# A change to a kernel

A Trainium2 kernel in raw Bass. Each change is traced through the code before it is run; then its result is given, and at the end why.

## The inputs

From the reference program:

~~~python
D_MODEL = 1024
BATCH = 1
SEQ = 512
DEPTH = 1
CHUNK = 64
SUB_CHUNK = 16
HG_DK = 128
HG_HEADS = D_MODEL // HG_DK
HG_DV = D_MODEL // HG_HEADS
HG_FD = HG_HEADS * HG_DK
HG_DI = HG_HEADS * HG_DV
LB_TAIL_LOGIT = 2.0
GM_BLOCK = 128
GM_WIDTH = D_MODEL
GM_GROUPS = 8
GM_CG = GM_WIDTH // GM_GROUPS
D_FF = -(-8 * D_MODEL // (3 * 256)) * 256
IN_WIDTH = 2 * HG_FD + 2 * HG_DI + 2 * GM_WIDTH + 2 * D_MODEL
IN_SPLITS = (HG_FD, 2 * HG_FD, 2 * HG_FD + HG_DI, 2 * HG_FD + 2 * HG_DI,
             2 * HG_FD + 2 * HG_DI + GM_WIDTH, 2 * HG_FD + 2 * HG_DI + 2 * GM_WIDTH,
             2 * HG_FD + 2 * HG_DI + 2 * GM_WIDTH + D_MODEL)
DEEPNORM_ALPHA = (2.0 * DEPTH) ** 0.25
DEEPNORM_BETA = (8.0 * DEPTH) ** -0.25
LN_EPS = 1e-5
RMS_EPS = 1e-6
_first_inputs = first_inputs
_narrow_inputs = first_inputs
DEPTH_2 = 2
HEAD_DIM = 64
ATTN_Q_HEADS = 8
ATTN_KV_HEADS = 2
ATTN_GROUP = ATTN_Q_HEADS // ATTN_KV_HEADS
ATTN_WIDTH = ATTN_Q_HEADS * HEAD_DIM
WINDOW = 128
def setup_inputs(seed=0):
    out = dict(first_inputs(seed))
    for name, value in second_inputs(seed + 1).items():
        if name != "x":
            out[name + "_2"] = value
    return out
def setup_inputs(seed=0):
    import zlib
    import numpy as np
    out = dict(_drawn_inputs(seed))
    spreads = {}
    factors = {'norm1_g_2': 5.833,
     'attn_q_norm_g_2': 200.0,
     'attn_k_norm_g_2': 200.0,
     'attn_sinks_2': 64.0,
     'rwkv_w2_2': 64.0,
     'rwkv_a0_2': 8.0,
     'rwkv_k_k_2': 200.0,
     'rwkv_k_a_2': 8.0,
     'rwkv_lnx_g_2': 200.0,
     'rwkv_lnx_b_2': 200.0,
     'norm2_g_2': 29.341}
    for name, (base, spread) in spreads.items():
        noise = np.random.default_rng([zlib.crc32(name.encode()), seed]).standard_normal(out[name].shape)
        drawn = base * np.exp(spread * noise) if base else spread * noise
        out[name] = jnp.asarray(drawn.astype(out[name].dtype))
    for name, factor in factors.items():
        out[name] = (out[name] * factor).astype(out[name].dtype)
    return out
~~~

## The kernel

This version passes the check below. Parts that the changes do not touch are left out, as marked.

~~~python
from contextlib import ExitStack
import numpy as np
import concourse.bass as bass
from concourse import mybir
F32, F32R = mybir.dt.float32, mybir.dt.float32r
ALU, ACT, AX = mybir.AluOpType, mybir.ActivationFunctionType, mybir.AxisListType
P = 128
T = 512
D = 1024
DT = D // P
FF = 2816
FT = FF // P
# ... lines 13 to 17 left out
BLK = 128
NBLK = T // BLK
PAIRS = 4
ALPHA = 2.0 ** 0.25
RWKV_DECAY = float(np.exp(np.float32(-0.5)))
KB = 256
# ... lines 24 to 30 left out
    at, out = 0, {}
# ... lines 32 to 35 left out
CONST, N_CONST = columns([("ident", 128), ("ones", 128), ("blk1", 128), ("chunk_start", T), ("upper", 64), ("incl", 64),
                          ("lower0", 64), ("level", 6 * 64), ("band", 256),
                          ("dup", 256), ("cd", 4), ("eps", 4)])
TABLE, N_TABLE = columns([("cos", T), ("sin", T), ("dmat", 8 * 128), ("xi", 4 * 128), ("zeta", 4 * 128), ("rot", 128)])
PAR1, N_PAR1 = columns([("c", 8), ("b_ada", 48), ("lb0", 8), ("lb1", 8), ("hg_w", 1), ("gm_w", 8), ("gm_b", 8),
                        ("b_gate", 16), ("ln1_w", 8), ("ln1_b", 8), ("ln2_w", 8), ("ln2_b", 8)])
PAR2, N_PAR2 = columns([("norm1", 8), ("norm2", 8), ("qg", 1), ("kg", 1), ("sinks", 8), ("mu", 14), ("w0", 4), ("a0", 4),
                        ("k_k", 4), ("k_a", 4), ("r_k", 4), ("ln_g", 4), ("ln_b", 4)])
MASKED = -1.0e30
HG = {"ks": 76, "state": 84, "val_t": 88, "kdec_t": 90, "k": 32, "lf": 34, "cum": 36, "qs": 38, "e1": 40, "qi": 42,
      "kdec": 104.5, "st": 106.5, "val": 34, "o": 38, "sq": 32, "rstd": 36}
RP = {"rn": 0, "kk": 8, "kb": 10, "cs": 40, "cx": 42, "ei": 84, "ex": 86, "e": 92, "rk": 94}
# ... lines 48 to 54 stand in the diff
    with ctx:
        def sb(name, cols, dt=F32):
            return ctx.enter_context(nc.sbuf_tensor(name, [P, cols], dt))
        sems = {}
        def sem(name):
            if name not in sems:
                sems[name] = ctx.enter_context(nc.semaphore(name))
            return sems[name]
        FILL = 8 * 128
        w_raw = sb("w_raw", 2 * FILL)
# ... lines 65 to 70 stand in the diff
        par1 = sb("par1", N_PAR1)
        par2 = sb("par2", LAYERS * N_PAR2)
        mod = sb("mod", 48)
        cond = sb("cond", 8)
        lbs = sb("lbs", 16)
        lbt = sb("lbt", 32)
        small = sb("small", 64)
        arena = sb("arena", int(ARENA_KB * KB))
# ... lines 79 to 84 stand in the diff
            if isinstance(at, int):
                return arena[:, lo + at:lo + at + n]
            return arena[:, bass.ds(lo + at, n)]
        def tile(t, n, at):
            return t[:, at:at + n] if isinstance(at, int) else t[:, bass.ds(at, n)]
        def C(name, n, at=0):
            return tile(con, n, CONST[name] + at)
        def TB(name, n, at=0):
            return A(92, n, TABLE[name] + at)
        def P1(name, at=0, n=1):
            return tile(par1, n, PAR1[name] + at)
        def P2(l, name, at=0, n=1):
            return tile(par2, n, l * N_PAR2 + PAR2[name] + at)
        def bank(b, n=512, at=0):
# ... lines 99 to 105 stand in the diff
            return ap.unsqueeze(1).broadcast_to([ap.shape[0], n, ap.shape[1]])
        def each(ap, n):
            return ap.unsqueeze(2).broadcast_to([ap.shape[0], ap.shape[1], n])
        w_loaded = [sem(f"w_loaded{s}") for s in range(2)]
# ... lines 110 to 121 left out
        def _(sp):
# ... lines 123 to 126 left out
            for k in range(2):
                sp.dma_start(A(16 * k, 16 * KB), dram["w_ada"][k]).then_inc(sem(f"ada_in{k}"), 16)
            for f in range(2):
                sp.dma_start(w_raw[:, f * FILL:(f + 1) * FILL], dram["fills"][f]).then_inc(w_loaded[f], 16)
            with sp.Fori(0, 5) as i:
                for k in range(2):
                    sp.wait_ge(sem("ada_used"), 2 * i + k + 1)
                    sp.dma_start(A(16 * k, 16 * KB),
                                 dram["w_ada"][bass.ds(2 * i + k + 2, 1)].rearrange("a p n -> (a p) n")).then_inc(sem(f"ada_in{k}"), 16)
            with sp.Fori(0, FILLS // 2 - 1) as i:
                for s in range(2):
                    sp.wait_ge(lo_ready, 2 * i + s + 1)
                    sp.dma_start(w_raw[:, s * FILL:(s + 1) * FILL],
                                 dram["fills"][bass.ds(2 * i + s + 2, 1)].rearrange("a p n -> (a p) n")).then_inc(w_loaded[s], 16)
# ... lines 141 to 145 left out
        def _(pool):
# ... lines 147 to 158 left out
            with pool.Fori(0, LAYERS) as l:
                f0 = l * FILLS_L + FILLS_1
                lo_parts(f0 + 3, 16)
                pool.wait_ge(sem("rp_done"), l * PAIRS + PAIRS)
# ... lines 163 to 176 left out
        def _(pe):
            mm = nc.tensor.matmul
# ... lines 179 to 235 left out
            def transposes(b, src, n=4):
                for k in range(n):
                    ins = nc.tensor.transpose(bank(b, 128, 128 * k), src(k), C("ident", 128))
                return ins
# ... lines 240 to 252 left out
            with pe.Fori(0, HEADS) as h:
# ... lines 254 to 276 left out
                mm(bank(6), C("ones", 128), hg("sq", T), start=True, stop=True).then_inc(sem("hg_var"), 1)
# ... lines 278 to 306 left out
            with pe.Fori(0, LAYERS) as l:
# ... lines 308 to 316 left out
                for n in range(4):
                    mm(bank(n), A(88, 128, 128 * n)[0:64], A(16, T, 12 * T)[0:64], start=True, stop=True).then_inc(sem("rw_lora"), 1)
                pe.wait_ge(sem("rp_mx"), l + 1)
                for n in range(4):
                    mm(bank(4 + n), A(88, 128, 128 * n)[64:128], A(16, T, 12 * T)[64:128], start=True, stop=True).then_inc(sem("rw_lora"), 1)
                for n in range(4):
                    pe.wait_ge(sem("rw_lev"), 12 * l + n + 1)
                    mm(bank(n), A(88, 128, 512 + 128 * n), A(16, T, 13 * T), start=True, stop=True).then_inc(sem("rw_lora"), 1)
                with pe.Fori(0, PAIRS) as p:
                    pe.wait_ge(sem("rp_rk"), 4 * l + p + 1)
                    mm(bank(5), C("blk1", 128), rp("rk", T), start=True, stop=True).then_inc(sem("rp_bn"), 1)
                with pe.Fori(0, NCH) as c:
# ... lines 329 to 373 left out
                    product(5, ("a", "state"), ("ak", "v_t")).then_inc(sem("rc_w"), 1)
# ... lines 375 to 380 left out
                    for p in pairs:
                        y = bank(7, 64, 64 * p)
                        mm(y, bd("state", p), r(p), start=True, stop=False)
                        mm(y, bd("us", p), rc("rbk", 64, 128 * p), start=False, stop=False)
                        ins = mm(y, bd("v_t", p), rc("rbk", 64, 128 * p + 64), start=False, stop=True)
                    ins.then_inc(sem("rc_y"), 1)
                    product(4, ("b_t", "us"), ("k_t", "v_t")).then_inc(sem("rc_n"), 1)
                pe.wait_ge(sem("rc_st"), (l + 1) * (NCH + 1))
                for h in range(2):
                    for p in (2 * h, 2 * h + 1):
                        ins = mm(bank(4 + p), C("blk1", 128), A(84, T, p * T), start=True, stop=True)
                    ins.then_inc(sem("ro_m"), 1)
                all_out(c0 + 12)
                for h in range(2):
                    pe.wait_ge(sem("ro_s"), 2 * l + h + 1)
                    for p in (2 * h, 2 * h + 1):
                        ins = mm(bank(p), C("blk1", 128), A(100, T, p * T), start=True, stop=True)
# ... lines 398 to 402 left out
                mm(bank(4), C("blk1", 128), at("sq", T), start=True, stop=True).then_inc(sem("ak_ss"), 1)
                transposes(5, lambda k: A(14, 128, 128 * k)).then_inc(sem("av_tr"), 1)
                pe.wait_ge(sem("ak_n"), l + 1)
                for j in range(2):
                    ins = mm(bank(6 + j), C("dup", 128, 128 * j), at("kn", T), start=True, stop=True)
# ... lines 408 to 463 stand in the diff
                gemm(f0 + 72, c0 + 21, 8, ready=sem("mix_lo"), value=8 * l + 16)
                mean_of_squares(2 * l + 1, "rms", lambda t: A(16, T, t * T))
                gemm(f0 + 80, c0 + 23, 44, ready=sem("rms_x"), value=8 * l + 8)
                gemm2816(f0 + 124, c0 + 34, l * FT + 2 * FT)
        @block.scalar
        def _(act):
            fn = nc.scalar.activation
            def hi(f, j):
# ... lines 472 to 474 left out
                fn(w_hi[:, s * FILL:(s + 1) * FILL], w_raw[:, (s % 2) * FILL:(s % 2 + 1) * FILL], ACT.Copy).then_inc(hi_ready, 1)
            def gemm(f, c, n, take=None):
                with act.Fori(0, n // 4) as i:
# ... lines 478 to 485 left out
            def gemm2816(f):
                with act.Fori(0, 2) as i:
# ... lines 488 to 491 left out
            def rstd(name, b, scale, eps, out_ap, done):
                fn(out_ap, bank(b), ACT.Ln, scale=scale, bias=C("eps", 1, eps))
                nc.scalar.drain()
                fn(out_ap, out_ap, ACT.Exp, scale=-0.5).then_inc(sem(done), 1)
            def norm_tail(n, name, eps):
                act.wait_ge(sem(name + "_var"), n + 1)
                rstd(name, 5, 1.0 / D, eps, A(34), name + "_rstd")
            def norm_hi(n, name):
                for q in range(4):
                    act.wait_ge(sem(name + "_u"), 4 * n + q + 1)
                    fn(XH[:, 2 * q * T:(2 * q + 2) * T], A(0, 2 * T, 2 * q * T), ACT.Copy).then_inc(sem(name + "_hi"), 1)
            def layer_norm(n, xc, sq):
                ln_exp_tables()
                for q in range(4):
                    act.wait_ge(sem("ln_xc"), 4 * n + q + 1)
                    fn(sq(2 * q), xc(2 * q), ACT.Square).then_inc(sem("ln_sq"), 1)
                norm_tail(n, "ln", 0)
            def ffn(f, c, n0):
                act.preload_act_table(ACT.Silu)
                with act.Fori(0, FT // 2) as i:
                    for j in range(4):
# ... lines 513 to 515 left out
                        else:
                            act.wait_ge(chunk_out[j], quarter(c) + i + 1)
                            fn(HH[:, bass.ds((2 * i + j // 2) * T, T)], A(105, T, j // 2 * T), ACT.Copy).then_inc(sem("ffn_hi"), 1)
# ... lines 519 to 522 left out
            def first_hi(f):
                act.wait_ge(w_loaded[f % 2], 16 * (f // 2) + 16)
                fn(w_hi[:, f * FILL:(f + 1) * FILL], w_raw[:, (f % 2) * FILL:(f % 2 + 1) * FILL], ACT.Copy).then_inc(hi_ready, 1)
# ... lines 526 to 541 left out
            with act.Fori(0, HEADS) as h:
# ... lines 543 to 556 left out
                fn(hg("val_t", T), bank(5), ACT.Copy).then_inc(sem("hg_tm"), 1)
                act.wait_ge(sem("hg_o"), h + 1)
                fn(hg("sq", T), bank(5), ACT.Square).then_inc(sem("hg_sq"), 1)
# ... lines 560 to 562 left out
                fn(HH[:, bass.ds(h * T, T)], hg("o", T), ACT.Copy).then_inc(sem("hg_hi"), 1)
            act.wait_ge(sem("hg_y"), HEADS)
            act.dma_start(A(32, 8 * 128), dram["gm_ws"]).then_inc(sem("gm_in"), 16)
            act.dma_start(A(36, 8 * 128), dram["gm_bs"].broadcast_to([P, 8 * 128])).then_inc(sem("gm_in"), 16)
# ... lines 567 to 570 left out
            for q in range(4):
                act.wait_ge(sem("ln_xc"), 4 + q + 1)
                fn(A(76, 2 * T, 2 * q * T), A(60, 2 * T, 2 * q * T), ACT.Square).then_inc(sem("ln_sq"), 1)
            act.wait_ge(sem("ln_var"), 2)
            rstd("ln", 5, 1.0 / D, 0, A(105), "ln_rstd")
            with act.Fori(0, 8) as g:
                act.wait_ge(sem("gm_tr"), g + 1)
                fn(A(42), bank(4), ACT.Copy).then_inc(sem("gm_vt"), 1)
# ... lines 579 to 583 left out
            for q in range(4):
                fn(HH[:, 2 * q * T:(2 * q + 2) * T], A(16, 2 * T, 2 * q * T), ACT.Copy).then_inc(sem("gm_hi"), 1)
            def sum_hi(n0):
                def take(i, j):
                    act.wait_ge(sem("mix_sum"), n0 + 4 * i + j + 1)
                    fn(XH[:, bass.ds((4 * i + j) * T, T)], A(60, T, (4 * i + j) * T), ACT.Copy).then_inc(sem("mix_hi"), 1)
# ... lines 590 to 603 left out
            with act.Fori(0, LAYERS) as l:
                f0, c0 = l * FILLS_L + FILLS_1, l * (CHUNKS_L // 4) + CHUNKS_1 // 4
                def rms_norm(k, c):
                    ln_exp_tables()
                    all_out(c)
                    for q in range(4):
                        fn(A(16, 2 * T, 2 * q * T), H[:, 2 * q * T:(2 * q + 2) * T], ACT.Square).then_inc(sem("rms_sq"), 1)
                    norm_tail(2 * l + k, "rms", 1)
                    norm_hi(2 * l + k, "rms")
                def take_at(kb):
                    return lambda i, j, done: fn(A(kb, T, (4 * i + j) * T), bank(j), ACT.Copy).then_inc(done, 1)
                rms_norm(0, c0)
                act.dma_start(A(88, 1024), dram["lora"][bass.ds(l, 1)].rearrange("a p n -> (a p) n")).then_inc(sem("lora_in"), 16)
# ... lines 617 to 625 left out
                fn(rp("rn", 4 * T), rp("rn", 4 * T), ACT.Sqrt).then_inc(sem("rp_rn"), 1)
# ... lines 627 to 636 left out
                with act.Fori(0, PAIRS) as p:
# ... lines 638 to 641 left out
                    fn(rp("ex", T), rp("cx", T), ACT.Exp, scale=-RWKV_DECAY).then_inc(sem("rp_e"), 1)
                act.preload_act_table(ACT.Sigmoid)
                with act.Fori(0, NCH) as c:
                    n = l * NCH + c + 1
                    def take(j):
                        act.wait_ge(fill_done, f0 + 16 + 4 * c + j + 1)
                        fn(rc("spill", T, T * j), bank(j), ACT.Copy if j == 3 else ACT.Sigmoid).then_inc(chunk_out[j], 1)
                        hi(f0 + 16 + 4 * c, j)
                        act.wait_ge(chunk_out[j], c0 + 4 + c + 1)
                        act.dma_start(scratch[bass.ds(l * 32 + 8 * j + c, 1)].rearrange("a p n -> (a p) n"),
                                      rc("spill", T, T * j)).then_inc(spilled[j], 16)
# ... lines 653 to 655 left out
                    fn(rc("v_t", T), bank(7), ACT.Copy).then_inc(sem("rc_trc"), 1)
                    for v in range(1, 6):
                        act.wait_ge(sem("rc_p"), 5 * n - 5 + v)
                        fn(rc("p", T), bank(5), ACT.Copy).then_inc(sem("rc_pc"), 1)
# ... lines 660 to 663 left out
                    fn(rc("p", T), bank(5), ACT.Copy).then_inc(sem("rc_wc"), 1)
                    act.wait_ge(sem("rc_u"), n)
                    fn(rc("us", T), bank(6), ACT.Copy).then_inc(sem("rc_uc"), 1)
                    take(3)
                    act.wait_ge(sem("rc_y"), n)
                    fn(A(84, 4 * T).rearrange("p (a t) -> p a t", a=PAIRS)[:, :, bass.ds(c * CHUNK, CHUNK)],
                       chunks(bank(7, 256)), ACT.Copy).then_inc(sem("rc_yc"), 1)
                    for j in range(4):
                        act.wait_ge(spilled[j], 16 * n)
                def from_scratch(dst, tile, tiles, done):
                    act.dma_start(dst.rearrange("p (a n) -> p a n", n=T),
                                  scratch[bass.ds(l * 32 + tile, tiles)].rearrange("a p n -> p a n")).then_inc(sem(done), 16)
# ... lines 676 to 679 left out
                for h in range(2):
                    act.wait_ge(sem("ro_c"), 2 * l + h + 1)
                    fn(two_pairs(100, h), two_pairs(92, h), ACT.Square).then_inc(sem("ro_s"), 1)
                for h in range(2):
                    act.wait_ge(sem("ro_v"), 2 * l + h + 1)
                    fn(two_pairs(24, h), bank(2 * h, 2 * T), ACT.Ln, scale=1.0 / 64, bias=C("eps", 1, 2))
                    nc.scalar.drain()
                    fn(two_pairs(24, h), two_pairs(24, h), ACT.Exp, scale=-0.5).then_inc(sem("ro_r"), 1)
                for h in range(2):
                    act.wait_ge(sem("ro_y"), 2 * l + h + 1)
                    fn(HH[:, 2 * h * T:(2 * h + 2) * T], two_pairs(92, h), ACT.Copy).then_inc(sem("ro_h"), 1)
                act.wait_ge(sem("ro_l"), 2 * l + 2)
                act.dma_start(A(92, N_TABLE), dram["table"]).then_inc(sem("table_in"), 16)
# ... lines 693 to 695 left out
                from_scratch(A(60, 4 * T), 28, 4, "rq_in")
# ... lines 697 to 701 left out
                fn(at("sq", T), A(12), ACT.Square).then_inc(sem("ak_sq"), 1)
                act.wait_ge(sem("ak_ss"), l + 1)
                rstd("ak", 4, 1.0 / 64, 1, at("rs", T), "ak_rs")
                act.wait_ge(sem("av_tr"), l + 1)
                fn(at("vt", T), bank(5), ACT.Copy)
                act.wait_ge(sem("ak_dup"), l + 1)
# ... lines 708 to 736 stand in the diff
                from_scratch(A(68, 8 * T), 0, 8, "gate_a_in")
                from_scratch(A(84, 8 * T), 16, 8, "gate_c_in")
                gemm512(f0 + 64)
                gemm512(f0 + 68)
                for j in range(8):
                    act.wait_ge(sem("mix_sum"), 16 * l + 16 + j + 1)
                    fn(XH[:, j * T:(j + 1) * T], A(16, T, j * T), ACT.Copy).then_inc(sem("mix_hi"), 1)
# ... lines 744 to 748 left out
        def _(dve):
            tt, ts, stt, cp = nc.vector.tensor_tensor, nc.vector.tensor_scalar, nc.vector.scalar_tensor_tensor, nc.vector.tensor_copy
            def drain():
                nc.vector.drain()
            def lo(dst, src, hi_part):
# ... lines 754 to 757 left out
            def norm_lo(n, name):
                for q in range(4):
                    dve.wait_ge(sem(name + "_hi"), 4 * n + q + 1)
                    s = slice(2 * q * T, (2 * q + 2) * T)
                    lo(XL[:, s], A(0, 2 * T, 2 * q * T), XH[:, s]).then_inc(sem(name + "_x"), 1)
            def layer_norm(n, src, xc, rs, scale, bias, dst, done):
                dve.wait_ge(sem("ln_sum"), n + 1)
                for q in range(4):
                    stt(chunks(xc(2 * q, 2), T), bc(bank(4), 2), -1.0 / D, chunks(src(2 * q, 2), T), ALU.mult, ALU.add).then_inc(sem("ln_xc"), 1)
                dve.wait_ge(sem("ln_rstd"), n + 1)
                for q in range(4):
                    tt(chunks(xc(2 * q, 2), T), chunks(xc(2 * q, 2), T), bc(rs, 2), ALU.mult)
                drain()
                for t in range(DT):
                    ins = ts(dst(t, 1), xc(t, 1), scale(t), bias(t), ALU.mult, ALU.add)
                    if t % 2:
                        ins.then_inc(sem(done), 1)
            def ffn(f, c, n0):
                with dve.Fori(0, FT // 2) as i:
                    for j in (1, 3):
# ... lines 778 to 783 left out
                        lo(HL[:, at_], A(105, T, k * T), HH[:, at_]).then_inc(sem("ffn_lo"), 1)
            def residual(f, c, n, step, scale=None):
                with dve.Fori(0, 2) as i:
                    for j in range(4):
                        dve.wait_ge(fill_done, f + step * (4 * i + j + 1))
                        h = H[:, bass.ds((4 * i + j) * T, T)]
                        if scale:
                            stt(h, bank(j), scale(4 * i + j), h, ALU.mult, ALU.add).then_inc(chunk_out[j], 1)
                        else:
                            tt(h, bank(j), h, ALU.add).then_inc(chunk_out[j], 1)
# ... lines 794 to 824 left out
            with dve.Fori(0, HEADS) as h:
# ... lines 826 to 828 left out
                ts(hg("k", T), hg("lf", T), -1.0, 1.0, ALU.mult, ALU.add).then_inc(sem("hg_f"), 1)
# ... lines 830 to 837 left out
                tt(chunks(hg("kdec", T)), each(last, CHUNK), chunks(hg("cum", T)), ALU.subtract).then_inc(sem("hg_ex"), 1)
# ... lines 839 to 849 left out
                cp(hg("val", T), A(60, T, h * T)).then_inc(sem("hg_q"), 1)
# ... lines 851 to 868 left out
                stt(hg("o", T), hg("o", T), P1("hg_w"), A(16, T, h * T), ALU.mult, ALU.mult).then_inc(sem("hg_out"), 1)
                dve.wait_ge(sem("hg_hi"), h + 1)
                lo(HL[:, bass.ds(h * T, T)], hg("o", T), HH[:, bass.ds(h * T, T)]).then_inc(sem("hg_y"), 1)
            dve.wait_ge(sem("gm_in"), 32)
            nc.vector.memset(chunks(A(32, 1024), 128)[64:128, :, 0:64], 0.0).then_inc(sem("gm_mask"), 1)
            all_out(48)
            layer_norm(1, at_kb(60), at_kb(60), A(105), lambda t: P1("gm_w", t), lambda t: P1("gm_b", t), at_kb(60), "ln_h")
            with dve.Fori(0, 8) as g:
                drain()
                cp(A(40), A(60, T, g * T)).then_inc(sem("gm_vs"), 1)
# ... lines 879 to 888 left out
            for q in range(4):
                dve.wait_ge(sem("gm_hi"), q + 1)
                s = slice(2 * q * T, (2 * q + 2) * T)
                lo(HL[:, s], A(16, 2 * T, 2 * q * T), HH[:, s]).then_inc(sem("gm_lo"), 1)
            all_out(72)
            with dve.Fori(0, 2) as i:
                for j in range(4):
# ... lines 896 to 899 left out
                    tt(A(60, T, k), A(60, T, k), A(76, T, k), ALU.add).then_inc(sem("mix_sum"), 1)
                for j in range(4):
                    k = (4 * i + j) * T
                    dve.wait_ge(sem("mix_hi"), 4 * i + j + 1)
                    lo(XL[:, bass.ds(k, T)], A(60, T, k), XH[:, bass.ds(k, T)]).then_inc(sem("mix_lo"), 1)
# ... lines 905 to 914 left out
            with dve.Fori(0, LAYERS) as l:
# ... lines 916 to 925 left out
                def shift(t, j, done):
# ... lines 927 to 931 left out
                    stt(z, d, P2(l, "mu", t), z, ALU.mult, ALU.add).then_inc(sem("rw_mix"), 1)
# ... lines 933 to 939 left out
                ts(rp("rn", 4 * T), bank(4, 4 * T), 1e-24, None, ALU.max).then_inc(sem("rp_mx"), 1)
                dve.wait_ge(sem("rp_rn"), l + 1)
                nc.vector.reciprocal(rp("rn", 4 * T), rp("rn", 4 * T))
                with dve.Fori(0, PAIRS) as p:
# ... lines 944 to 950 left out
                    tt(rp("cx", T), rp("cs", T), SG, ALU.subtract).then_inc(sem("rp_cs"), 1)
# ... lines 952 to 958 left out
                    stt(rp("rk", T), R, P2(l, "r_k", p), AA, ALU.mult, ALU.mult).then_inc(sem("rp_rk"), 1)
# ... lines 960 to 969 left out
                nc.vector.memset(rc("state", 512), 0.0).then_inc(sem("rc_st"), 1)
                with dve.Fori(0, NCH) as c:
# ... lines 972 to 981 left out
                    level(rc("rbk", 512), 7, C("incl", 64)).then_inc(sem("rc_out"), 1)
# ... lines 983 to 986 left out
                    for v in range(1, 6):
                        if v < 5:
                            level(rc(f"al{(v + 1) % 2}", 512), 4, C("level", 64, 64 * (v + 1)))
                            dve.wait_ge(sem("rc_d"), 4 * n - 4 + v)
                            tt(rc("t", 512), rc("t", 512), bank(6), ALU.add).then_inc(sem("rc_al"), 1)
                        dve.wait_ge(sem("rc_e"), 5 * n - 5 + v)
                        tt(rc("u", 512), rc("u", 512), bank(7), ALU.add).then_inc(sem("rc_uu"), 1)
                    dve.wait_ge(sem("rc_n"), n)
                    tt(rc("state", 512), rc("state", 512), bank(4), ALU.add)
                    drain()
                    dve.wait_ge(sem("rc_yc"), n)
                    el = chunks(rc("el", 32), 8)[:, :, bass.ds(c, 1)].broadcast_to([P, PAIRS, 128])
                    tt(chunks(rc("state", 512), 128), chunks(rc("state", 512), 128), el, ALU.mult).then_inc(sem("rc_st"), 1)
                two_pairs = lambda kb, h: A(kb, 2 * T, 2 * h * T)
                for h in range(2):
                    dve.wait_ge(sem("ro_m"), 2 * l + h + 1)
                    stt(two_pairs(92, h), bank(4 + 2 * h, 2 * T), -1.0 / 64, two_pairs(84, h), ALU.mult, ALU.add).then_inc(sem("ro_c"), 1)
                for h in range(2):
# ... lines 1005 to 1008 left out
                    for p in (2 * h, 2 * h + 1):
                        ts(A(92, T, p * T), A(92, T, p * T), P2(l, "ln_g", p), P2(l, "ln_b", p), ALU.mult, ALU.add)
                    drain()
                    tt(y, y, two_pairs(16, h), ALU.add)
                    drain()
                    tt(y, y, two_pairs(52, h), ALU.mult).then_inc(sem("ro_y"), 1)
                for h in range(2):
                    dve.wait_ge(sem("ro_h"), 2 * l + h + 1)
                    s = slice(2 * h * T, (2 * h + 2) * T)
                    lo(HL[:, s], two_pairs(92, h), HH[:, s]).then_inc(sem("ro_l"), 1)
                def gated(f, c, gate, first, h0):
                    for j in range(8):
# ... lines 1021 to 1027 left out
                        else:
                            tt(g, bank(j % 4), g, ALU.mult).then_inc(chunk_out[j % 4], 1)
                            drain()
                            tt(m, m, g, ALU.add).then_inc(sem("mix_sum"), 1)
                dve.wait_ge(sem("ro_h"), 2 * l + 2)
                dve.wait_ge(sem("gate_b_in"), 16 * l + 16)
                gated(f0 + 48, c0 + 12, 60, True, 0)
                all_out(c0 + 17)
# ... lines 1036 to 1059 stand in the diff
                            nc.vector.reciprocal(small[:, 36:40], small[:, 32:36])
# ... lines 1061 to 1103 stand in the diff
                dve.wait_ge(sem("at_yh"), 2 * l + 2)
                lo(HL[:, 4 * T:8 * T], A(60, 4 * T), HH[:, 4 * T:8 * T]).then_inc(sem("at_y"), 1)
                dve.wait_ge(sem("gate_a_in"), 16 * l + 16)
                gated(f0 + 64, c0 + 17, 68, False, 4)
                dve.wait_ge(sem("gate_c_in"), 16 * l + 16)
                gated(f0 + 68, c0 + 19, 84, False, 8)
                for j in range(8):
                    dve.wait_ge(sem("mix_hi"), 8 * l + 8 + j + 1)
                    lo(XL[:, j * T:(j + 1) * T], A(16, T, j * T), XH[:, j * T:(j + 1) * T]).then_inc(sem("mix_lo"), 1)
# ... lines 1113 to 1116 left out
def columns_of(v):
    return v.reshape(-1, P).T
def shape_constants():
    con = np.zeros((P, N_CONST), np.float32)
    def put(name, a):
        con[:, CONST[name]:CONST[name] + a.shape[1]] = a
    r = np.arange(P)
    half, i64 = r % 64, np.arange(64)
    put("ident", np.eye(P))
    put("ones", np.ones((P, P)))
    put("blk1", (r[:, None] // 64 == r[None, :] // 64))
    put("chunk_start", np.broadcast_to(np.arange(T)[None] % CHUNK != 0, (P, T)))
# ... lines 1129 to 1136 left out
    put("band", np.where(seen, 0.0, MASKED))
    put("dup", np.concatenate([r[:, None] == 64 * j + half[None] for j in range(2)], axis=1))
    put("eps", np.broadcast_to(np.float32([[1e-5, 1e-6, 64e-5, 0.0]]), (P, 4)))
    table = np.zeros((P, N_TABLE), np.float32)
    def put_t(name, a):
        table[:, TABLE[name]:TABLE[name] + a.shape[1]] = a
    inv = np.float32(1.0) / np.power(np.float32(10000.0), np.arange(32, dtype=np.float32) * np.float32(2.0) / np.float32(64))
    angle = np.arange(T, dtype=np.float32)[None] * inv[r % 32][:, None].astype(np.float32)
    put_t("cos", np.cos(angle))
# ... lines 1146 to 1154 left out
    rot = np.zeros((P, P))
# ... lines 1156 to 1159 left out
def kernel(**inputs):
# ... lines 1161 to 1173 left out
        out, at = [], [0] * len(parts)
# ... lines 1175 to 1195 left out
    con, table = shape_constants()
# ... lines 1197 to 1223 left out
~~~

## The check

Each version is built for the chip and then run in the instruction-level simulator with its race detector on. The run must end, and the outputs must be finite and agree with the reference within bounds. A version can fail by a data race, a semaphore race, a deadlock, NaN or inf, wrong values, a read of memory that it has not written, or a refusal by the build. The simulator fills memory that was never written with NaN and refuses most reads of bytes that still belong to an earlier tile.

## Change 1, to the kernel above

~~~diff
--- before.py
+++ after.py
@@ -48,7 +48,7 @@
 RC = {"a": 0, "b": 2, "k": 4, "v": 6, "ak": 8, "b_t": 10, "k_t": 40, "v_t": 42, "u": 44, "t": 46, "p": 48, "us": 50,
       "state": 92, "al0": 94, "al1": 96, "rbk": 98, "el": 100, "spill": 101}
 AT = {"sq": 0, "rs": 2, "kn": 4, "vt": 6, "kd": 8, "sc": 40, "pb": 44, "pt": 48, "kj": 104.5, "qs": 106.5, "vj": 108.5}
-RT = {"qr": 0, "kr": 2, "qx": 4, "kz": 6, "vs": 8, "t1": 10, "t2": 12, "rs": 14, "kz_t": 40, "v_t": 42, "st": 44, "state": 48, "sq": 50}
+RT = {"qr": 0, "kr": 2, "qx": 4, "kz": 6, "vs": 8, "t1": 10, "t2": 12, "rs": 14, "kz_t": 16, "v_t": 18, "st": 20, "state": 24, "sq": 26}
 ARENA_KB = 109.5
 def build(nc, dram, out, scratch):
     ctx = ExitStack()
@@ -65,6 +65,7 @@
         w_hi = sb("w_hi", 4 * FILL, F32R)
         w_lo = sb("w_lo", 4 * FILL, F32R)
         H = sb("H", DT * T)
+        x_at = nc.sbuf_base
         XH = sb("XH", DT * T, F32R)
         XL = sb("XL", DT * T, F32R)
         con = sb("con", N_CONST)
@@ -79,6 +80,7 @@
         arena_at = nc.sbuf_base - int(ARENA_KB * KB) * 4
         HH = nc.alloc_sbuf_tensor_at("HH", [P, FT * T], F32R, offset=arena_at)
         HL = nc.alloc_sbuf_tensor_at("HL", [P, FT * T], F32R, offset=arena_at + 4 * FT * T)
+        X32 = nc.alloc_sbuf_tensor_at("X32", [P, 2 * DT * T], F32, offset=x_at)
         psum = ctx.enter_context(nc.psum_tensor("psum", [P, 8 * 512], F32))
         def A(kb, n=T, at=0):
             lo = int(kb * KB)
@@ -99,7 +101,10 @@
             return psum[:, 512 * b + at:512 * b + at + n]
         def region(table):
             return lambda name, n, at=0: A(table[name], n, at)
-        hg, rp, rc, at, rt = (region(table) for table in (HG, RP, RC, AT, RT))
+        hg, rp, rc, at = (region(table) for table in (HG, RP, RC, AT))
+        def rt(name, n, at=0):
+            lo = RT[name] * KB + at
+            return X32[:, lo:lo + n]
         def chunks(ap, c=CHUNK):
             return ap.rearrange("p (a c) -> p a c", c=c)
         def bc(ap, n):
@@ -408,56 +413,63 @@
                 ins.then_inc(sem("ak_dup"), 1)
                 with pe.Fori(0, PAIRS) as p:
                     n = l * PAIRS + p
-                    pe.wait_ge(sem("at_sq"), n + 1)
-                    mm(bank(4), C("blk1", 128), at("sq", T), start=True, stop=True).then_inc(sem("at_ss"), 1)
-                    pe.wait_ge(sem("at_q"), n + 1)
-                    for hh in range(2):
-                        r = slice(64 * hh, 64 * hh + 64)
+                    halves = (slice(0, 64), slice(64, 128))
+                    def scores(hh):
                         for b in range(NBLK):
                             k0, k1 = max(0, BLK * (b - 1)), BLK * (b + 1)
-                            ins = mm(bank(4 + 2 * hh, k1 - k0, 256 * b + 256 - (k1 - k0)), at("qs", 128, 128 * b)[r],
-                                     at("kj", k1 - k0, k0)[r], start=True, stop=True)
+                            ins = mm(bank(4, k1 - k0, 256 * b + 256 - (k1 - k0)), at("qs", 128, 128 * b)[halves[hh]],
+                                     at("kj", k1 - k0, k0)[halves[hh]], start=True, stop=True)
                         ins.then_inc(sem("at_sc"), 1)
-                    for hh in range(2):
-                        pe.wait_ge(sem("at_pn"), 2 * n + hh + 1)
+                    def probs_t(hh):
                         for s in range(1, 8):
-                            ins = nc.tensor.transpose(bank(0, 128, 128 * s), at("pb", 128, 128 * s), C("ident", 128))
+                            ins = nc.tensor.transpose(bank(6 - 2 * hh, 128, 128 * s), at("pb", 128, 128 * s), C("ident", 128))
                         ins.then_inc(sem("at_pt"), 1)
-                        pe.wait_ge(sem("at_ptc"), 2 * n + hh + 1)
+                    def weighted(hh):
                         for b in range(NBLK):
-                            o = psum[64 * hh:64 * hh + 64, 1024 + 128 * b:1024 + 128 * b + 128]
+                            o = bank(6, 128, 128 * b)[halves[hh]]
                             if b:
                                 mm(o, at("vj", 64, 64 * (b - 1)), at("pt", 128, 256 * b), start=True, stop=False)
                             ins = mm(o, at("vj", 64, 64 * b), at("pt", 128, 256 * b + 128), start=b == 0, stop=True)
                         ins.then_inc(sem("at_o"), 1)
-                with pe.Fori(0, PAIRS) as p:
-                    n = l * PAIRS + p
                     pe.wait_ge(sem("table_in"), 16 * l + 16)
                     pe.wait_ge(sem("rq_in"), 16 * l + 16)
+                    pe.wait_ge(sem("at_sq"), n + 1)
+                    mm(bank(7), C("blk1", 128), at("sq", T), start=True, stop=True).then_inc(sem("at_ss"), 1)
                     pe.wait_ge(sem("rt_in"), n + 1)
-                    mm(bank(4), TB("rot", 128), A(60, T, p * T), start=True, stop=True)
-                    mm(bank(5), TB("rot", 128), A(68, T, p * T), start=True, stop=True).then_inc(sem("rt_rot"), 1)
+                    mm(bank(0), TB("rot", 128), A(60, T, p * T), start=True, stop=True)
+                    mm(bank(1), TB("rot", 128), A(68, T, p * T), start=True, stop=True).then_inc(sem("rt_rot"), 1)
+                    pe.wait_ge(sem("at_q"), n + 1)
+                    scores(0)
                     pe.wait_ge(sem("rt_qk"), n + 1)
-                    transposes(6, lambda k: rt("kz", 128, 128 * k))
-                    transposes(7, lambda k: rt("vs", 128, 128 * k)).then_inc(sem("rt_tr"), 1)
+                    transposes(2, lambda k: rt("kz", 128, 128 * k))
+                    transposes(3, lambda k: rt("vs", 128, 128 * k)).then_inc(sem("rt_tr"), 1)
                     for hh in range(2):
-                        r = slice(64 * hh, 64 * hh + 64)
                         for b in range(NBLK):
-                            ins = mm(bank(4 + hh, 128, 128 * b), rt("kr", 128, 128 * b)[r], rt("qr", 128, 128 * b)[r], start=True, stop=True)
+                            ins = mm(bank(hh, 128, 128 * b), rt("kr", 128, 128 * b)[halves[hh]], rt("qr", 128, 128 * b)[halves[hh]], start=True, stop=True)
                     ins.then_inc(sem("rt_sc"), 1)
+                    pe.wait_ge(sem("at_m"), 2 * n + 1)
+                    scores(1)
                     pe.wait_ge(sem("rt_tm"), n + 1)
                     for b in range(NBLK - 1):
-                        ins = mm(bank(7, 128, 128 * b), rt("kz_t", 128, 128 * b), rt("v_t", 128, 128 * b), start=True, stop=True)
+                        ins = mm(bank(3, 128, 128 * b), rt("kz_t", 128, 128 * b), rt("v_t", 128, 128 * b), start=True, stop=True)
                     ins.then_inc(sem("rt_kv"), 1)
+                    pe.wait_ge(sem("at_pn"), 2 * n + 1)
+                    probs_t(0)
                     pe.wait_ge(sem("rt_r"), n + 1)
                     for b in range(NBLK):
-                        mm(bank(6, 128, 128 * b), rt("state", 128, 128 * b), rt("qx", 128, 128 * b), start=True, stop=False)
+                        mm(bank(2, 128, 128 * b), rt("state", 128, 128 * b), rt("qx", 128, 128 * b), start=True, stop=False)
                         for hh in range(2):
-                            ins = mm(psum[64 * hh:64 * hh + 64, 512 * 6 + 128 * b:512 * 6 + 128 * b + 128],
-                                     rt("v_t", 64, 128 * b + 64 * hh), rt("st", 128, 512 * hh + 128 * b), start=False, stop=True)
+                            ins = mm(bank(2, 128, 128 * b)[halves[hh]], rt("v_t", 64, 128 * b + 64 * hh), rt("st", 128, 512 * hh + 128 * b),
+                                     start=False, stop=True)
                     ins.then_inc(sem("rt_o"), 1)
+                    pe.wait_ge(sem("at_ptc"), 2 * n + 1)
+                    weighted(0)
                     pe.wait_ge(sem("rt_sq"), n + 1)
-                    mm(bank(4), C("blk1", 128), rt("sq", T), start=True, stop=True).then_inc(sem("rt_var"), 1)
+                    mm(bank(0), C("blk1", 128), rt("sq", T), start=True, stop=True).then_inc(sem("rt_var"), 1)
+                    pe.wait_ge(sem("at_pn"), 2 * n + 2)
+                    probs_t(1)
+                    pe.wait_ge(sem("at_ptc"), 2 * n + 2)
+                    weighted(1)
                 pe.wait_ge(sem("at_y"), 2 * l + 2)
                 gemm512(f0 + 64, c0 + 17, 0)
                 gemm512(f0 + 68, c0 + 19, 4)
@@ -708,29 +720,32 @@
                 fn(at("kd", 2 * T), bank(6, 2 * T), ACT.Copy).then_inc(sem("ak_kv"), 1)
                 with act.Fori(0, PAIRS) as p:
                     n = l * PAIRS + p
-                    act.wait_ge(sem("at_in"), n + 1)
-                    fn(at("sq", T), A(52, T, p * T), ACT.Square).then_inc(sem("at_sq"), 1)
-                    act.wait_ge(sem("at_ss"), n + 1)
-                    rstd("at", 4, 1.0 / 64, 1, at("rs", T), "at_rs")
-                    for hh in range(2):
+                    def exps(hh):
                         act.wait_ge(sem("at_m"), 2 * n + hh + 1)
                         for b in range(NBLK):
                             fn(at("pb", 256, 256 * b), at("sc", 256, 256 * b), ACT.Exp, bias=small[:, b:b + 1], accum_out=small[:, 8 + b:9 + b])
                         fn(small[:, 16:20], small[:, 0:4], ACT.Exp, bias=P2(l, "sinks", 2 * p + hh)).then_inc(sem("at_p"), 1)
+                    def probs_out(hh):
                         act.wait_ge(sem("at_pt"), 2 * n + hh + 1)
-                        fn(at("pt", 896, 128), bank(0, 896, 128), ACT.Copy).then_inc(sem("at_ptc"), 1)
+                        fn(at("pt", 896, 128), bank(6 - 2 * hh, 896, 128), ACT.Copy).then_inc(sem("at_ptc"), 1)
+                    act.wait_ge(sem("at_in"), n + 1)
+                    fn(at("sq", T), A(52, T, p * T), ACT.Square).then_inc(sem("at_sq"), 1)
+                    act.wait_ge(sem("at_ss"), n + 1)
+                    rstd("at", 7, 1.0 / 64, 1, at("rs", T), "at_rs")
+                    act.wait_ge(sem("rt_tr"), n + 1)
+                    fn(rt("kz_t", T), bank(2), ACT.Copy)
+                    fn(rt("v_t", T), bank(3), ACT.Copy).then_inc(sem("rt_tm"), 1)
+                    exps(0)
+                    probs_out(0)
+                    act.wait_ge(sem("rt_o"), n + 1)
+                    fn(rt("sq", T), bank(2), ACT.Square).then_inc(sem("rt_sq"), 1)
+                    exps(1)
+                    act.wait_ge(sem("rt_var"), n + 1)
+                    rstd("rt", 0, 1.0 / 64, 1, rt("rs", T), "rt_rs")
+                    probs_out(1)
                     act.wait_ge(sem("at_o"), 2 * n + 2)
                     fn(small[:, 60:61], small[:, 60:61], ACT.Copy)
-                    fn(A(52, T, p * T), bank(2), ACT.Copy).then_inc(sem("at_ao"), 1)
-                with act.Fori(0, PAIRS) as p:
-                    n = l * PAIRS + p
-                    act.wait_ge(sem("rt_tr"), n + 1)
-                    fn(rt("kz_t", T), bank(6), ACT.Copy)
-                    fn(rt("v_t", T), bank(7), ACT.Copy).then_inc(sem("rt_tm"), 1)
-                    act.wait_ge(sem("rt_o"), n + 1)
-                    fn(rt("sq", T), bank(6), ACT.Square).then_inc(sem("rt_sq"), 1)
-                    act.wait_ge(sem("rt_var"), n + 1)
-                    rstd("rt", 4, 1.0 / 64, 1, rt("rs", T), "rt_rs")
+                    fn(A(52, T, p * T), bank(6), ACT.Copy).then_inc(sem("at_ao"), 1)
                 fn(HH[:, 0:4 * T], A(52, 4 * T), ACT.Copy).then_inc(sem("at_yh"), 1)
                 act.wait_ge(sem("rt_done"), l * PAIRS + PAIRS)
                 fn(HH[:, 4 * T:8 * T], A(60, 4 * T), ACT.Copy).then_inc(sem("at_yh"), 1)
@@ -1036,24 +1051,20 @@
                 dve.wait_ge(sem("ak_rs"), l + 1)
                 stt(at("kn", T), A(12), P2(l, "kg"), at("rs", T), ALU.mult, ALU.mult).then_inc(sem("ak_n"), 1)
                 nc.vector.memset(at("sc", 128), MASKED)
+                nc.vector.memset(rt("state", 128), 0.0)
                 with dve.Fori(0, 2) as j:
                     with dve.Fori(0, 2) as i:
                         n = l * PAIRS + 2 * j + i
                         p = 2 * j + i
-                        dve.wait_ge(sem("ak_kv"), l + 1)
-                        cp(at("kj", T), at("kd", T, j * T))
-                        cp(chunks(at("vj", 256)), chunks(at("vt", T), 128)[:, :, bass.ds(64 * j, 64)]).then_inc(sem("at_in"), 1)
-                        dve.wait_ge(sem("at_rs"), n + 1)
-                        stt(at("qs", T), A(52, T, p * T), P2(l, "qg"), at("rs", T), ALU.mult, ALU.mult).then_inc(sem("at_q"), 1)
-                        for hh in range(2):
+                        def scores(hh):
                             dve.wait_ge(sem("at_sc"), 2 * n + hh + 1)
-                            b = 4 + 2 * hh
-                            stt(at("sc", 128, 128), bank(b, 128, 128), 0.125, C("band", 128, 128), ALU.mult, ALU.add)
-                            stt(chunks(at("sc", 768, 256), 256), chunks(bank(b, 768, 256), 256), 0.125, bc(C("band", 256), 3), ALU.mult, ALU.add)
+                            stt(at("sc", 128, 128), bank(4, 128, 128), 0.125, C("band", 128, 128), ALU.mult, ALU.add)
+                            stt(chunks(at("sc", 768, 256), 256), chunks(bank(4, 768, 256), 256), 0.125, bc(C("band", 256), 3), ALU.mult, ALU.add)
                             drain()
                             nc.vector.reduce_max(small[:, 24:28], chunks(at("sc", 1024), 256), AX.X)
                             drain()
                             ts(small[:, 0:4], small[:, 24:28], P2(l, "sinks", 2 * p + hh), -1.0, ALU.max, ALU.mult).then_inc(sem("at_m"), 1)
+                        def normalise(hh):
                             dve.wait_ge(sem("at_p"), 2 * n + hh + 1)
                             tt(small[:, 32:36], small[:, 8:12], small[:, 16:20], ALU.add)
                             drain()
@@ -1061,43 +1072,48 @@
                             drain()
                             pb = chunks(at("pb", 1024), 256)
                             tt(pb, pb, each(small[:, 36:40], 256), ALU.mult).then_inc(sem("at_pn"), 1)
-                            dve.wait_ge(sem("at_ptc"), 2 * n + hh + 1)
+                        q, k = A(60, T, p * T), A(68, T, p * T)
+                        drain()
+                        dve.wait_ge(sem("ak_kv"), l + 1)
+                        dve.wait_ge(sem("table_in"), 16 * l + 16)
+                        dve.wait_ge(sem("rq_in"), 16 * l + 16)
+                        cp(at("kj", T), at("kd", T, j * T))
+                        cp(chunks(at("vj", 256)), chunks(at("vt", T), 128)[:, :, bass.ds(64 * j, 64)]).then_inc(sem("at_in"), 1)
+                        cp(rt("vs", T), A(76, T, p * T)).then_inc(sem("rt_in"), 1)
+                        tt(rt("qr", T), q, TB("cos", T), ALU.mult)
+                        stt(rt("kr", T), k, 0.125, TB("cos", T), ALU.mult, ALU.mult)
+                        dve.wait_ge(sem("at_rs"), n + 1)
+                        stt(at("qs", T), A(52, T, p * T), P2(l, "qg"), at("rs", T), ALU.mult, ALU.mult).then_inc(sem("at_q"), 1)
+                        dve.wait_ge(sem("rt_rot"), n + 1)
+                        tt(rt("t1", T), bank(0), TB("sin", T), ALU.mult)
+                        stt(rt("t2", T), bank(1), 0.125, TB("sin", T), ALU.mult, ALU.mult)
+                        drain()
+                        tt(rt("qr", T), rt("qr", T), rt("t1", T), ALU.add)
+                        tt(rt("kr", T), rt("kr", T), rt("t2", T), ALU.add)
+                        drain()
+                        tt(chunks(rt("qx", T), 128), chunks(rt("qr", T), 128), bc(TB("xi", 128, 128 * p), 4), ALU.mult)
+                        tt(chunks(rt("kz", T), 128), chunks(rt("kr", T), 128), bc(TB("zeta", 128, 128 * p), 4), ALU.mult).then_inc(sem("rt_qk"), 1)
+                        scores(0)
+                        dve.wait_ge(sem("rt_sc"), n + 1)
+                        for hh in range(2):
+                            tt(chunks(rt("st", T, T * hh), 128), chunks(bank(hh), 128), bc(TB("dmat", 128, 128 * (2 * p + hh)), 4), ALU.mult)
+                        dve.wait_ge(sem("rt_kv"), n + 1)
+                        tt(chunks(rt("t1", 384), 128), chunks(bank(3, 384), 128), bc(C("blk1", 128), 3), ALU.mult)
+                        drain()
+                        for b in range(NBLK - 1):
+                            ins = stt(rt("state", 128, 128 * b + 128), rt("state", 128, 128 * b), C("cd", 1, p), rt("t1", 128, 128 * b), ALU.mult, ALU.add)
+                            if b < NBLK - 2:
+                                drain()
+                        ins.then_inc(sem("rt_r"), 1)
+                        normalise(0)
+                        scores(1)
+                        dve.wait_ge(sem("rt_rs"), n + 1)
+                        tt(rt("t2", T), bank(2), rt("rs", T), ALU.mult)
+                        drain()
+                        tt(q, rt("t2", T), A(84, T, p * T), ALU.mult).then_inc(sem("rt_done"), 1)
+                        normalise(1)
                         dve.wait_ge(sem("at_o"), 2 * n + 2)
                 dve.wait_ge(sem("at_ao"), l * PAIRS + PAIRS)
-                nc.vector.memset(rt("state", 128), 0.0)
-                with dve.Fori(0, PAIRS) as p:
-                    n = l * PAIRS + p + 1
-                    drain()
-                    dve.wait_ge(sem("table_in"), 16 * l + 16)
-                    dve.wait_ge(sem("rq_in"), 16 * l + 16)
-                    cp(rt("vs", T), A(76, T, p * T)).then_inc(sem("rt_in"), 1)
-                    q, k = A(60, T, p * T), A(68, T, p * T)
-                    tt(rt("qr", T), q, TB("cos", T), ALU.mult)
-                    stt(rt("kr", T), k, 0.125, TB("cos", T), ALU.mult, ALU.mult)
-                    dve.wait_ge(sem("rt_rot"), n)
-                    tt(rt("t1", T), bank(4), TB("sin", T), ALU.mult)
-                    stt(rt("t2", T), bank(5), 0.125, TB("sin", T), ALU.mult, ALU.mult)
-                    drain()
-                    tt(rt("qr", T), rt("qr", T), rt("t1", T), ALU.add)
-                    tt(rt("kr", T), rt("kr", T), rt("t2", T), ALU.add)
-                    drain()
-                    tt(chunks(rt("qx", T), 128), chunks(rt("qr", T), 128), bc(TB("xi", 128, 128 * p), 4), ALU.mult)
-                    tt(chunks(rt("kz", T), 128), chunks(rt("kr", T), 128), bc(TB("zeta", 128, 128 * p), 4), ALU.mult).then_inc(sem("rt_qk"), 1)
-                    dve.wait_ge(sem("rt_sc"), n)
-                    for hh in range(2):
-                        tt(chunks(rt("st", T, T * hh), 128), chunks(bank(4 + hh), 128), bc(TB("dmat", 128, 128 * (2 * p + hh)), 4), ALU.mult)
-                    dve.wait_ge(sem("rt_kv"), n)
-                    tt(chunks(rt("t1", 384), 128), chunks(bank(7, 384), 128), bc(C("blk1", 128), 3), ALU.mult)
-                    drain()
-                    for b in range(NBLK - 1):
-                        ins = stt(rt("state", 128, 128 * b + 128), rt("state", 128, 128 * b), C("cd", 1, p), rt("t1", 128, 128 * b), ALU.mult, ALU.add)
-                        if b < NBLK - 2:
-                            drain()
-                    ins.then_inc(sem("rt_r"), 1)
-                    dve.wait_ge(sem("rt_rs"), n)
-                    tt(rt("t2", T), bank(6), rt("rs", T), ALU.mult)
-                    drain()
-                    tt(q, rt("t2", T), A(84, T, p * T), ALU.mult).then_inc(sem("rt_done"), 1)
                 dve.wait_ge(sem("at_yh"), 2 * l + 1)
                 lo(HL[:, 0:4 * T], A(52, 4 * T), HH[:, 0:4 * T]).then_inc(sem("at_y"), 1)
                 drain()
~~~

### Trace

1. Hunks in order.
   - RT table: the last five names move to offsets 16 to 26.
   - `x_at = nc.sbuf_base` is taken between `H` and `XH`.
   - `X32` is a new F32 alias, 2*8*512 = 8192 columns, at `x_at`.
   - `rt` now slices `X32` instead of the arena.
   - PE: the attention and retention pair loops merge; attention uses banks 4 to 7, retention banks 0 to 3.
   - ACT: the same merge, with `exps` and `probs_out`.
   - DVE: the same merge inside the nested j, i loops; the `state` memset moves before the loop and the inner `at_ptc` wait goes.

2. Does the `rt` layout overlap itself or run out? In units of 256 columns: qr 0, kr 2, qx 4, kz 6, vs 8, t1 10, t2 12, rs 14, kz_t 16, v_t 18, st 20 (1024 columns, to 24), state 24, sq 26 to 28. The end is 7168 of 8192 columns. All `at` arguments given to `rt` are Python ints, so the slices are static. XH and XL hold 4096 columns each, and the alias is exactly their sum. `arena_at` already derives an address from `nc.sbuf_base`, and all these sizes are multiples of 16 KiB or 1 KiB. No SBUF is added.

3. Is XH/XL still live when `rt` first writes it? The first write is `nc.vector.memset(rt("state", 128), 0.0)`, in XL. DVE has passed `all_out(c0 + 17)` by then. Fill numbers f0+52 to f0+64 fit chunks c0+14 to c0+17, so that wait covers the last printed product group before attention; the body of that group is left out. The later `gemm512(f0 + 64)` follows HH/HL, gated by `at_y`. XH is next written by ACT after `wait_ge(sem("mix_sum"), 16 * l + 16 + j + 1)`, and XL by DVE after `mix_hi`; DVE has then finished every `rt` access, having waited for `rt_rs` and `at_o`. Lifetimes are disjoint.

4. Deadlock, n = 0. DVE gives at_in=1 and rt_in=1; ACT gives at_sq=1; PE gives at_ss=1 and rt_rot=1; ACT gives at_rs=1; DVE gives at_q=1 and rt_qk=1. PE runs `scores(0)` (at_sc=1), transposes (rt_tr=1), rt_sc=1, then waits at_m=1. DVE `scores(0)` needs only at_sc=1, so at_m=1 comes before DVE stops on rt_kv. PE runs `scores(1)`, takes rt_tm=1 from ACT, gives rt_kv=1. DVE gives rt_r=1; ACT's `exps(0)` gives at_p=1; DVE gives at_pn=1 and, from at_sc=2, at_m=2.

5. Continuing: PE `probs_t(0)` gives at_pt=1, rt_o=1; ACT gives at_ptc=1, then rt_sq=1; PE runs `weighted(0)`, then rt_var=1. ACT `exps(1)` has at_m=2, gives at_p=2, then rt_rs=1. DVE gives rt_done=1, at_pn=2. PE at_pt=2, ACT at_ptc=2, PE at_o=2, ACT at_ao=1; DVE leaves on at_o=2. A middle trip n=2 uses at_sc 5 and 6, at_o 6; the last, n=3, ends at at_o=8, at_ao=4, rt_done=4, which are the values awaited afterwards. The order closes for every trip.

6. Banks 4 and 5. `scores` writes 1024 columns from bank 4, and both heads now share them. Head 1 waits `at_m` 2n+1, which follows DVE's last read of head 0. `probs_t(1)` writes bank 4 columns 128 to 1023 after at_pn=2n+2, so after DVE's scores read. The next trip's `scores(0)` follows this trip's PE wait on at_ptc=2n+2, so ACT's read is over. On the first trip, bank 4 held `ak_ss` (read before ak_rs) and bank 5 held `av_tr` (read before ak_kv); at_q follows both.

7. Banks 6 and 7. `at_ss` in bank 7 comes after at_sq, which ACT issues after its copies of `bank(6, 2 * T)` or the previous trip's output. `probs_t(0)` reaches bank 7 after at_pn=2n+1, downstream of at_rs. `weighted(0)` writes bank 6 after at_ptc=2n+1. Does `weighted(1)` destroy head 0's half? The Trainium PSUM page of the skill says a starting matmul clears bits over the bank for the quadrants written only, and clears no data; the halves are 0-63 and 64-127, and each accumulation pair is issued back to back. Both halves survive until ACT's read after at_o=2n+2.

8. Banks 0 to 3. Rotations into 0 and 1 follow rt_in, after DVE's previous rt_rs wait and `st` reads. `rt_sc` rewrites them after rt_qk, behind t1 and t2. `rt_var` in bank 0 follows rt_r, so the `st` reads are done. Transposes in 2 and 3 follow rt_qk; rt_kv in 3 and rt_o in 2 follow rt_tm. ACT's Square of bank 2 ends before rt_sq, and DVE's read waits rt_rs, so two engines never read bank 2 together.

9. Shared attention buffers, now interleaved. `sc` and `small[:, 0:4]`: DVE's `normalise(0)` waits at_p=2n+1 before `scores(1)` writes. `small` 8:12 and 16:20: `exps(1)` waits at_m=2n+2, after `normalise(0)`'s reads. `pb`: `exps(1)` follows `probs_out(0)`'s wait on at_pt=2n+1, so PE has read it. `pt`: `probs_out(1)` waits at_pt=2n+2, whose transposes follow `weighted(0)` on PE; the Trainium TensorE page of the skill states matmuls complete in program order. `vj` and `kj`: the closing at_o wait precedes the next copy. The removed `at_ptc` wait on DVE guarded nothing that PE and ACT do not order.

10. `rt` reuse across trips: qx, st, v_t are last read before rt_o; DVE waited rt_rs, behind it. kz_t is read before rt_kv, and ACT later waited rt_o. `sq` is read before rt_var, which ACT waited. On DVE each read-after-write has a `drain()` between: t1/qr, qx/kz, kv into t1, state chain, t2. `state` block 0 stays zero, since writes go to 128 and up, so every pair starts fresh. The moved memset therefore needs one run per layer.

11. Table and inputs: DVE and PE both wait table_in and rq_in before the first use of A(92) or A(60). The table spans 92 to 104.5 and stops at `kj`. The tail writes HH units 0 to 8 after the loop, over sq, rs, kn, vt, whose last readers ran before at_o; HL 44 to 52 covers pb and pt, written after at_ao. gate DMAs over 68 to 100 are issued after rt_done=4. None is early.

12. Operands: DVE and ACT read at most one PSUM tensor per instruction, and matmul operands keep partition halves. Dynamic `p = 2*j+i` enters the same helper forms as before.

13. Forecast: no fault found. The riskiest new access is the `rt` state write into XL, closed by `all_out(c0 + 17)`; the shared score banks close on `pe.wait_ge(sem("at_m"), 2 * n + 1)`. A remaining doubt lies in the left-out product lines. The version should pass.

Verdict before the run: it passes the check (chance of passing: 88 in 100).

### Result

The version failed with a data race.

~~~text
RaceCondition: Single-core race (core 0)
READ(arena) without proper synchronization with prior op WRITE(arena) which is Activation instruction #834, but this READ is only synchronized with Activation instructions through #832.
Prior Instruction I-5401 : ACT Activation out=[dt.float32@arena_set:R[Activation_tmp_5343][[28032, 128], [1, 512]]] in=[dt.float32@psum_set+3072:[[4096, 128], [1, 512]], 0, 1, 0] func=ActivationFunctionType.Copy  update:S[at_ao]++1
Current Instruction I-5404 : ACT Activation out=[dt.float32r@HH_49_set:[[11264, 128], [1, 2048]]] in=[dt.float32@arena_set+13312:[[28032, 128], [1, 2048]], 0, 1, 0] func=ActivationFunctionType.Copy  update:S[at_yh]++1
~~~

## Trying a fix

The earlier write is ACT's last `fn(A(52, T, p * T), bank(6), ACT.Copy)`: PSUM offset 3072 is 6 * 512, and it increments `at_ao`. The read is `fn(HH[:, 0:4 * T], A(52, 4 * T), ACT.Copy)`: arena offset 13312 is 52 * 256. It now follows with no wait between. ACT's last wait, `at_o`, proves through PE's `at_ptc` only the `pt` copy, likely #832; it cannot cover #834, issued after it.

Before the change the retention loop stood between: DVE waited for `at_ao` before `rt_in`, and ACT's `rt_tr` wait lay behind that. Merging the ACT loops removed this path. A repair must supply completion of all four output copies before the read. The later `rt_done` wait cannot, since `rt_done` precedes `at_ao`.

~~~diff
--- before.py
+++ after.py
@@ -747,4 +747,5 @@
                     fn(small[:, 60:61], small[:, 60:61], ACT.Copy)
                     fn(A(52, T, p * T), bank(6), ACT.Copy).then_inc(sem("at_ao"), 1)
+                act.wait_ge(sem("at_ao"), l * PAIRS + PAIRS)
                 fn(HH[:, 0:4 * T], A(52, 4 * T), ACT.Copy).then_inc(sem("at_yh"), 1)
                 act.wait_ge(sem("rt_done"), l * PAIRS + PAIRS)
~~~

Each layer raises `at_ao` four times, so `l * PAIRS + PAIRS` is reached exactly when the fourth copy completes, and the read is then ordered behind every writer of `A(52, 4 * T)`. ACT issued those increments itself before the wait, so no cycle arises; the next layer's increments come after it. No space is added. The remaining risk is a second race hidden behind this one, in the tail or in left-out lines; the printed waits show none. Chance of passing: 90 in 100.

The patched version passed the check.

The run confirms that waiting for `at_ao` closes the reported race and that no second fault showed; the patched version was not run on a chip. The patch cures the fault and keeps the merged loops. Only the last trip's copy lacked the order, and the count of four is how that copy is awaited. ACT gives up any overlap of its `HH` copy with that copy. The printed lines show no other place to mend.

## Why change 1 failed

The deciding rule is the message's: program order on ACT does not synchronise a write with a later read, so the read needs a completion wait, or a drain such as `rstd` puts between its `ACT.Ln` write and its `ACT.Exp` read.

Chip harm is unclear. The Trainium skill's VectorE page reports stale same-engine reads without a semaphore, including a ScalarE accumulator case. This reader passes 1536 columns before the last pair's data, and no run shows that shape.

The trace in hindsight. No step visited the `HH` copy's read of `A(52, 4 * T)`. Step 5 recorded at_ao=1 and spoke of "the values awaited afterwards", without asking which engine awaits them: the printed waiter is `dve.wait_ge(sem("at_ao"), l * PAIRS + PAIRS)`. Step 11 checked what the tail overwrites and which readers were finished, but not who wrote the tail's source. ACT following ACT was silently taken as ordered, so step 11's "None is early" and step 13's "no fault found" do not hold. Step 6 also miscounts: for `b = 0` the score matmul starts at column 128, so `scores` writes 896 columns, 128 to 1023 from bank 4, and not 1024; the failure does not turn on it.

Step 7 also argues bank 7 from ACT's issue order. That step is sound: PE waits on the later ACT increment `at_sq`, and such a wait by another engine covers earlier ACT compute instructions (not the DMAs that ACT issued), as `rt_tm` covers the `kz_t` copy that has no increment. A second path agrees: PE itself waits `at_ptc` 2n+2 in the previous trip, and on the first trip `at_in` follows `ak_kv`.

To carry over. When two loops are merged, take each buffer that the new loop writes and find what orders its next reader behind the write, even on the same engine: a semaphore path or, on the same engine, a drain. A removed loop may have carried that path through other engines.
